# A change to a kernel

A Trainium2 kernel in raw Bass. Each change is traced through the code before it is run; then its result is given, and at the end why.

## The inputs

From the reference program:

~~~python
D_MODEL = 1024
BATCH = 1
SEQ = 256
DEPTH = 4
CTX_LEN = 256
GRID_W = 64
N_MIXERS = 4
QBLOCK = 128
ROPE_THETA = 10000.0
NORM_EPS = 1e-6
LN_EPS = 1e-5
N_MOD = 6
A_HEADS = 16
A_KV_HEADS = 4
A_HEAD_DIM = 64
B_HEADS = 8
B_HEAD_DIM = 64
C_HEADS = 4
C_KEY_DIM = D_MODEL // 2
C_VAL_DIM = D_MODEL
C_GATE_RANK = 16
C_GATE_NORMALIZER = 16.0
C_CHUNK = 64
D_HEADS = 16
D_HEAD_DIM = 64
WIN_R = 8
WIN_C = 16
FF_DIM = 2816
CONV_W = 3
DEEPNORM_ALPHA = (2 * DEPTH) ** 0.25
DEEPNORM_BETA = (8 * DEPTH) ** -0.25
kernel_name = "hybrid_diffusion_interleaved_block"
~~~

The reference program's inputs, by name, type and shape:

~~~text
x: float32 [1, 256, 1024]
c: float32 [1, 1024]
ctx: float32 [1, 256, 1024]
c_ctx: float32 [1024]
mod_w: float32 [4, 1024, 6144]
mod_b: float32 [4, 6144]
ln1_g: float32 [4, 1024]
ln1_b: float32 [4, 1024]
ffn_w_up: float32 [4, 1024, 5632]
ffn_conv_w: float32 [4, 3, 5632]
ffn_conv_b: float32 [4, 5632]
ffn_w_down: float32 [4, 2816, 1024]
ln2_g: float32 [4, 1024]
ln2_b: float32 [4, 1024]
a_w_qkv: float32 [1, 1024, 1536]
a_q_norm: float32 [1, 64]
a_k_norm: float32 [1, 64]
a_w_o: float32 [1, 1024, 1024]
b_w_qkv: float32 [1, 1024, 3072]
b_lambda_q1: float32 [1, 64]
b_lambda_k1: float32 [1, 64]
b_lambda_q2: float32 [1, 64]
b_lambda_k2: float32 [1, 64]
b_subln: float32 [1, 128]
b_w_o: float32 [1, 1024, 1024]
c_w_in: float32 [1, 1024, 3104]
c_w_gate_fwd: float32 [1, 16, 512]
c_b_gate_fwd: float32 [1, 512]
c_w_gate_bwd: float32 [1, 16, 512]
c_b_gate_bwd: float32 [1, 512]
c_norm: float32 [1, 256]
c_w_o: float32 [1, 1024, 1024]
d_w_qkv: float32 [1, 1024, 3072]
d_rpb: float32 [1, 16, 15, 31]
d_w_o: float32 [1, 1024, 1024]
~~~

## The kernel

This version passes the check below. Parts that the changes do not touch are left out, as marked.

~~~python
import functools
import math
from collections import namedtuple
from contextlib import ExitStack
import numpy as np
import concourse.bass as bass
import concourse.mybir as mybir
f32, f32r = mybir.dt.float32, mybir.dt.float32r
ACT, ALU = mybir.ActivationFunctionType, mybir.AluOpType
AX = mybir.AxisListType.X
P = 128
D, DEPTH = 1024, 4
CTX, LAT = 256, 256
T = CTX + LAT
DT = D // P
FF = 2816
FT = FF // P
GRID_W = 64
# ... lines 19 to 27 left out
R_LAYER = 256
# ... lines 29 to 35 stand in the diff
MAPS, TURN = 5, 3
SLAB = 1024
NB = 512
# ... lines 39 to 45 left out
def constants():
# ... lines 47 to 58 left out
    pair = i % 32
# ... lines 60 to 67 stand in the diff
    window = np.tile(np.where(col_in, 0.0, -1e30).astype(np.float32)[::-1], (2, 1))
# ... lines 69 to 72 left out
class Count:
    def __init__(self, sem):
        self.sem, self.n = sem, 0
    def up(self, ins, by=1):
# ... lines 77 to 86 stand in the diff
    return [m for m in range(48) if 4 + m * (2 * FT - 4) // 48 == 2 * j + k] if i + 1 < layers else []
def qkv_tiles(i):
    return list(range(8, 16)) + list(range(8)) if i == 3 else list(range(16))
Event = namedtuple("Event", "dt cols part last")
def halves(st):
    return [slice(CTX, T)] if st // 2 == DEPTH - 1 else [slice(0, CTX), slice(CTX, T)]
def make_events(st):
    if len(halves(st)) == 1:
        return [Event(dt, halves(st)[0], None, dt == DT - 1) for dt in range(DT)]
    whole = 4 if st % 2 == 0 else 7
# ... lines 97 to 163 stand in the diff
        def place(name, shape, dt=f32, at=None):
            size = int(np.prod(shape[1:])) * mybir.dt.size(dt)
            offset = top[0] if at is None else at[0]
            (top if at is None else at)[0] += (size + 63) // 64 * 64
            return nc.alloc_sbuf_tensor_at(name, list(shape), dt, offset=offset)
        xn = place("xn", [P, DT, T])
        h_hi, h_lo = place("h_hi", [P, DT, T], f32r), place("h_lo", [P, DT, T], f32r)
        raw = [place(f"slab_raw{s}", [P, SLAB]) for s in range(SLOTS)]
        whi = [place(f"slab_hi{s}", [P, SLAB], f32r) for s in range(SLOTS)]
        wlo = [place(f"slab_lo{s}", [P, SLAB], f32r) for s in range(SLOTS)]
        swap_at, rotary_at = [top[0] + 4 * K_SWAP], [top[0] + 4 * K_COS]
        cst = place("cst", [P, K_N])
# ... lines 176 to 178 left out
        prm = place("prm", [P, DEPTH * R_LAYER])
        k_endT, scores = place("k_endT", [P, CH], at=prm_at), place("scores", [P, CH], at=prm_at)
        modT = [place(f"modT{s}", [P, N_MOD * DT, 2]) for s in range(2)]
# ... lines 182 to 192 stand in the diff
        res_t = [place(f"res_t{s}", [P, T], at=work) for s in range(2)]
# ... lines 194 to 204 left out
        at = [arena]
# ... lines 206 to 208 left out
        at = [arena]
        g_hi, g_lo = place("g_hi", [P, FT, T], f32r, at=at), place("g_lo", [P, FT, T], f32r, at=at)
        hb = [place(f"hb{s}", [P, 2, CTX], at=at) for s in range(2)]
        at = [arena]
# ... lines 213 to 218 left out
        at = [own]
# ... lines 220 to 223 left out
        at = [own]
# ... lines 225 to 227 left out
        at = [own]
        bias = place("bias", [P, D_HEADS, 6 * GRID_W], at=at)
        window = place("window", [P, GRID_W], at=at)
        at = [arena + 4 * (16 * T + 4 * D)]
# ... lines 232 to 247 left out
        at = [arena]
# ... lines 249 to 251 left out
        bank = [nc.alloc_psum_tensor(f"bank{b}", [P, NB], f32) for b in range(8)]
        LN_SUM, LN_SQ, MOD_ACC, MOD_T = bank[4], bank[5], bank[6], bank[7]
        def sem(name):
            return ctx.enter_context(nc.semaphore(name))
        loaded = [sem(f"slab_loaded{s}") for s in range(SLOTS)]
        s_hi, s_lo, s_used = sem("slab_hi_ready"), sem("slab_lo_ready"), sem("slab_used")
# ... lines 258 to 265 stand in the diff
            "residual_added", "sum_added", "squared", "squares_added", "stats_full",
            "mean_ready", "var_ready", "rstd_ready", "centred", "xn_ready"))
        s_cond_z, s_x1 = sem("cond_cleared"), sem("latents_modulated")
        s_x0, s_part, s_res = sem("input_turned"), sem("context_projected"), sem("context_residual_scaled")
        s_hf = sem("h_modulated")
        s_hhi, s_hlo = sem("h_hi_ready"), sem("h_lo_ready")
        s_tap1, s_tap2, s_silu, s_gmul, s_ghi, s_glo = (sem(n) for n in (
            "conv_centre_tap", "conv_left_tap", "silu_done", "gated", "g_hi_ready", "g_lo_ready"))
        s_dve, s_act = sem("dve_step"), sem("act_step")
        s_kd, s_window = sem("keys_doubled"), sem("bias_masked")
        s_lam_p, s_lam_d, s_lam_e, s_gains = (sem(n) for n in (
            "lambda_products", "lambda_dots", "lambda_exps", "gains_ready"))
        s_outf, s_outt, s_outv, s_out = sem("out_scaled"), sem("out_transposed"), sem("out_copied"), sem("out_stored")
        att = {}
        for i in (0, 1, 3):
            att[i] = {n: sem(f"{n}_{i}") for n in (
                "qk_ready", "swapped", "score_full", "biased", "context_copied", "negmax", "exped", "p_ready", "p_turned",
                "pt_ready", "pv_full", "o_hi", "o_lo")}
            if i < 2:
                att[i].update({n: sem(f"{n}_{i}") for n in ("squared_h", "ss_full", "rs_ready", "o_normed")})
        att[2] = {n: sem(f"gla_{n}") for n in (
# ... lines 287 to 289 left out
        block = ctx.enter_context(nc.Block())
# ... lines 291 to 297 stand in the diff
            return [s for s in ((0, slice(0, CTX)), (1, slice(CTX, T))) if s[1].start < c.stop and c.start < s[1].stop]
        events = [make_events(st) for st in range(2 * layers)]
        def slab_range(st, e):
            i, ev = st // 2, events[st][e]
            if st % 2 == 0:
                return at_slab["wo", i][ev.dt], at_slab["wo", i][ev.dt] + 1
            return at_slab["down", i][ev.dt], at_slab["down", i][ev.dt] + 3
# ... lines 305 to 324 left out
        def gain(st):
# ... lines 326 to 329 left out
            return prm[:, r:r + DT], prm[:, r + DT:r + 2 * DT]
        def mod(st, which):
# ... lines 332 to 340 stand in the diff
            if kind == "v":
                _, name, c, q = s
                return a[name][0, 4 * q * P:(4 * q + 4) * P, c:c + 256].rearrange("(k p) c -> p k c", p=P), 4
            if kind == "up":
                _, i, c = s
# ... lines 346 to 353 stand in the diff
            n = (A_HEADS, B_HEADS, 0, D_HEADS)[i]
# ... lines 355 to 372 left out
        def half(ap, l, right_half):
# ... lines 374 to 376 left out
        def _(sp):
# ... lines 378 to 399 stand in the diff
                    if table < 12:
                        par, r = table // 6, table % 6
                        sp.dma_start(bias[64 * par:64 * par + 64, :, GRID_W * r:GRID_W * r + GRID_W],
# ... lines 403 to 410 stand in the diff
        @block.scalar
        def _(act):
            step = Count(s_act)
            act.dma_start(small_row[:], a["small"]).then_inc(s_small, 16)
            rounded = [0]
            def split(n):
                if n >= n_slabs:
# ... lines 418 to 429 stand in the diff
            def modulate(st, p, pr):
# ... lines 431 to 465 left out
            def scaled(st, fg, e):
# ... lines 467 to 480 left out
                ins.then_inc(s_res if ev.part == 0 else s_free["act"], 1)
            def residual(st, fg):
# ... lines 483 to 485 left out
                whole = sum(x.part is None for x in ev)
                for e in range(whole):
                    splits_to(slab_range(st, e)[1] - 1 + AHEAD)
# ... lines 489 to 496 stand in the diff
                    return
                end = slab_range(st, len(ev) - 1)[1]
                for e in range(whole, DT):
                    splits_to(min(slab_range(st, e)[1] - 1 + AHEAD, end - 1))
# ... lines 501 to 538 left out
            def qkv_norm_rope(n, fg):
# ... lines 540 to 545 left out
                for ft in range(10):
# ... lines 547 to 549 left out
                    act.wait_ge(s_used, n)
                    if ft >= 2:
                        act.wait_ge(S["ss_full"], ft - 1)
# ... lines 553 to 561 stand in the diff
                    n += 1
# ... lines 563 to 569 left out
            def qkv_plain(i, n, fg):
                S = att[i]
                for ft in range(16):
# ... lines 573 to 576 left out
                    dst = qk[:, tile, :]
# ... lines 578 to 585 left out
            def attention(i):
                S, U = att[i], attention_units(i)
# ... lines 588 to 598 left out
                for u in range(len(U) + TURN + 7):
# ... lines 600 to 614 left out
                    if 0 <= u - TURN < len(U):
# ... lines 616 to 622 left out
                        slot, block = (w // 2 % 2, w % 2) if i == 1 else (2 * (w // 4 % 2) + w % 2, w // 2 % 2)
# ... lines 624 to 626 left out
                    if i == 1:
                        for stage, lag in enumerate((TURN + 3, TURN + 5, TURN + 6)):
# ... lines 629 to 638 left out
                            else:
# ... lines 640 to 646 stand in the diff
                        act.wait_ge(S["pv_full"], pv_count(w + 1))
                        if i == 0:
                            nc.scalar.activation(h_hi[:, o, :], bank[6 + o % 2][:], ACT.Copy).then_inc(S["o_hi"], 1)
                        else:
                            nc.scalar.activation(h_hi[:, o, c].rearrange("p (r c) -> p r c", c=GRID_W),
                                                 mirrored(bank[6 + o % 2][:, c]), ACT.Copy).then_inc(S["o_hi"], 1)
# ... lines 653 to 738 left out
            def gla():
# ... lines 740 to 762 left out
                for w in range(C_ITEMS):
# ... lines 764 to 775 left out
                    if w % 4 == 3:
# ... lines 777 to 805 stand in the diff
                if i == 0:
# ... lines 807 to 821 left out
                def round_product(j):
                    act.wait_ge(s_gmul, FT * i + 1 + j)
                    nc.scalar.activation(g_hi[:, j, c], g32[j % 2][:, c], ACT.Copy).then_inc(s_ghi, 1)
                for j in range(FT):
                    u = j % 2
                    for k in range(2):
                        n = at_slab["up", i][2 * j + k]
                        splits_to(n + AHEAD)
                        act.wait_ge(s_used, n + 1)
                        tile = FT * k + j
                        nc.scalar.activation(
                            conv[k][u][:, c], bank[(fg + 2 * j + k) % 4][:, c], ACT.Identity,
# ... lines 834 to 841 stand in the diff
                        round_product(j - 1)
                round_product(FT - 1)
                residual(st + 1, start["down", i][1])
            for k in range(DT):
                act.wait_ge(s_xn, n_steps(2 * layers, 0, k // 2) + 1)
# ... lines 847 to 850 left out
        def _(dve):
# ... lines 852 to 855 left out
            rounded = [0]
            def split(n):
                if n >= n_slabs:
# ... lines 859 to 877 stand in the diff
                to = modT[i % 2][:].rearrange("p (g b) s -> p g b s", b=4)
                bias_b = prm[:, R_LAYER * i:R_LAYER * i + N_MOD * DT].rearrange("p (g b) -> p g b", b=4)
                for s in range(2):
                    ins = nc.vector.tensor_tensor(to[:, g0:g1, :, s], of[:, g0:g1, :, s], bias_b[:, g0:g1, :], ALU.add)
# ... lines 882 to 922 left out
            def add(st, fg, e):
                ev = events[st][e]
                if ev.part == 0:
                    dve.wait_ge(s_res, context_events_before(st, e) + 1)
                else:
                    dve.wait_ge(s_free["act"], freed[fg + ev.dt][1])
                nc.vector.scalar_tensor_tensor(xn[:, ev.dt, ev.cols], xn[:, ev.dt, ev.cols],
                                               coef[st % 2][:, 4, ev.dt:ev.dt + 1], res_t[e % 2][:, ev.cols],
                                               ALU.mult, ALU.add).then_inc(s_y, 1)
            def add_square(st, e):
# ... lines 933 to 938 left out
                nc.vector.tensor_tensor(acc_q[:, ev.cols], acc_q[:, ev.cols], sq[e % 2][:, ev.cols],
                                        ALU.add).then_inc(s_qsum, 1)
            def residual(st, fg):
# ... lines 942 to 945 left out
                for e in range(whole):
                    splits_to(slab_range(st, e)[1] - 1 + AHEAD)
                    add(st, fg, e)
                    if e:
                        add_square(st, e - 1)
                    if e == 1 and st % 2 and i + 1 < layers:
# ... lines 952 to 963 stand in the diff
                end = slab_range(st, len(ev) - 1)[1]
                for e in range(whole, DT):
                    splits_to(min(slab_range(st, e)[1] - 1 + AHEAD, end - 1))
                    add(st, fg, e)
# ... lines 968 to 1017 left out
            def rope(S, ft, ps, tmp):
# ... lines 1019 to 1023 left out
                nc.vector.tensor_tensor(qk[:, ft, CTX:T], qk[:, ft, CTX:T], tmp[:], ALU.add).then_inc(S["qk_ready"], 1)
            def qkv_norm_rope(n, fg):
# ... lines 1026 to 1031 left out
                for ft in range(10):
                    if ft:
                        split(n + AHEAD)
                    n += 1
                    if ft >= 1:
# ... lines 1037 to 1046 stand in the diff
                v_out(n, fg + 10, 1)
# ... lines 1048 to 1061 left out
            def attention(i):
                S, U = att[i], attention_units(i)
# ... lines 1064 to 1076 left out
                for u in range(len(U) + TURN + 7):
# ... lines 1078 to 1093 left out
                    if 0 <= w < len(U):
# ... lines 1095 to 1103 left out
                        else:
# ... lines 1105 to 1107 left out
                            nc.vector.scalar_tensor_tensor(p1[w % MAPS][:, 0:nk], p2[w % MAPS][:, 0:nk],
                                                           stat[:, 5, w:w + 1], p1[w % MAPS][:, 0:nk],
                                                           ALU.mult, ALU.add).then_inc(S["p_ready"], 1)
                    w = u - TURN - 5
                    if i == 1 and 0 <= w < len(U) and w % per_o == per_o - 1:
                        o = w // per_o
                        dve.wait_ge(S["rs_ready"], o + 1)
                        if o:
# ... lines 1116 to 1122 stand in the diff
                        dve.wait_ge(S["o_hi"], o + 1)
                        lo, source, hi = h_lo[:, o, c], (o32 if i == 1 else bank[6 + o % 2])[:, c], h_hi[:, o, c].bitcast(f32)
                        if i == 3:
                            rows_of = "p (r c) -> p r c"
                            lo, source, hi = lo.rearrange(rows_of, c=GRID_W), mirrored(source), hi.rearrange(rows_of, c=GRID_W)
                        nc.vector.tensor_tensor(lo, source, hi, ALU.subtract).then_inc(S["o_lo"], 1)
# ... lines 1129 to 1257 left out
                head_lo(C_HEADS - 1)
# ... lines 1259 to 1289 stand in the diff
            dve.wait_ge(s_x0, DT)
            for pr in range(PAIRS):
                if pr:
                    dve.wait_ge(s_hlo, h_steps(0, 1, pr - 1) + 1)
                for k in range(2 * pr, 2 * pr + 2):
# ... lines 1295 to 1303 stand in the diff
                if i == 0:
# ... lines 1305 to 1314 left out
                def round_rest(j):
                    dve.wait_ge(s_ghi, FT * i + 1 + j)
                    nc.vector.tensor_tensor(g_lo[:, j, c], g32[j % 2][:, c], g_hi[:, j, c].bitcast(f32),
                                            ALU.subtract).then_inc(s_glo, 1)
                for j in range(FT):
                    u = j % 2
                    for k in range(2):
                        group = 2 * j + k
                        splits_to(at_slab["up", i][group] + AHEAD)
                        dve.wait_ge(s_tap1, 2 * FT * i + group + 1)
                        w = R_LAYER * i + R_CW + FT * k + j
                        runs = "p (s t) -> p s t"
                        ps = bank[(fg + group) % 4][:, c].rearrange(runs, t=LAT)
                        dst = conv[k][u][:, c].rearrange(runs, t=LAT)
                        nc.vector.scalar_tensor_tensor(dst[:, :, 1:LAT], ps[:, :, 0:LAT - 1], prm[:, w:w + 1],
                                                       dst[:, :, 1:LAT], ALU.mult, ALU.add).then_inc(s_tap2, 1)
                        dve.wait_ge(s_tap2, 2 * FT * i + group + 1)
# ... lines 1332 to 1345 stand in the diff
            for q in range(4):
                dve.wait_ge(s_outt, q + 1)
                nc.vector.tensor_copy(out_tok[:, q // 2, NB * (q % 2):NB * (q % 2) + NB], bank[q][:]).then_inc(s_outv, 1)
        @block.gpsimd
        def _(pool):
            def add(st, e):
                ev = events[st][e]
                pool.wait_ge(s_y, events_before(st, e) + 1)
                if e == 0:
                    nc.gpsimd.tensor_copy(acc_s[:, ev.cols], xn[:, 0, ev.cols]).then_inc(s_sum, 1)
                else:
                    pool.wait_ge(s_sum, sums_before(st, e))
                    nc.gpsimd.tensor_tensor(acc_s[:, ev.cols], acc_s[:, ev.cols], xn[:, ev.dt, ev.cols],
                                            ALU.add).then_inc(s_sum, 1)
# ... lines 1360 to 1452 left out
        def _(pe):
# ... lines 1454 to 1459 left out
            def split_ready(n):
                pe.wait_ge(s_hi, n + 1)
                pe.wait_ge(s_lo, n + 1)
# ... lines 1463 to 1495 left out
            def group_free(fg):
# ... lines 1497 to 1513 stand in the diff
                    pe.wait_ge(s_mod_in, part)
                for b in range(4):
                    ins = mm(MOD_T[:, 2 * GROUPS * b:2 * GROUPS * (b + 1)], mod_row[:, b * P:(b + 1) * P], sel,
# ... lines 1517 to 1550 left out
            def qkv_norm_rope(n, fg):
# ... lines 1552 to 1562 left out
                for ft in range(10):
                    if ft == 0:
                        split_ready(n + 1)
                        for k in range(DT):
                            if k % 2 == 0:
                                pe.wait_ge(s_hlo, h_steps(0, 1, k // 2) + 1)
                            for j in range(2):
                                slot, wc = (n + j) % SLOTS, slice(k * P, (k + 1) * P)
                                ins = three(bank[(fg + j) % 4][:], whi[slot][:, wc], wlo[slot][:, wc], h_hi[:, k, :],
                                            h_lo[:, k, :], k == 0, k == DT - 1)
                                if k == DT - 1:
                                    ins.then_inc(s_used, 1)
                    elif ft >= 2:
                        group_free(fg + ft)
                        project(n, bank[(fg + ft) % 4], h_hi, h_lo, slice(0, T), done=s_used)
                    n += 1
                    if ft:
                        squares(ft - 1)
# ... lines 1581 to 1588 stand in the diff
            def qkv_plain(i, n, fg):
# ... lines 1590 to 1599 left out
            def turn(S, ft, fg):
                pe.wait_ge(s_free["act"], freed[fg + ft][1])
# ... lines 1602 to 1604 left out
            def attention(i):
                S, U = att[i], attention_units(i)
# ... lines 1607 to 1635 left out
                for u in range(-1, len(U) + TURN + 4):
# ... lines 1637 to 1640 left out
                    if 0 <= w < len(U):
# ... lines 1642 to 1647 left out
                            ins = nc.tensor.transpose(pb[:, kt * P:kt * P + P], p1[w % MAPS][:, kt * P:kt * P + P], ident)
# ... lines 1649 to 1655 stand in the diff
                        o = w // per_o
# ... lines 1657 to 1664 left out
                    if i != 1 and 0 <= w < len(U) and w % 4 == 2:
                        quad = w // 4
                        hd, s, _ = U[4 * quad]
# ... lines 1668 to 1791 left out
            pe.wait_ge(s_cond, 32)
# ... lines 1793 to 1802 stand in the diff
                    pe.wait_ge(s_rows, 16)
                    for b in range(2):
                        for r in range(4):
                            ins = nc.tensor.transpose(bank[2 + b][:, r * P:r * P + P], rows[:, 4 * b + r, :], ident)
                        ins.then_inc(s_rows_t, 1)
                if g in (1, 2):
                    pe.wait_ge(s_tok, 32)
                    for k in range(4 * g - 4, 4 * g):
                        if k >= 2:
                            pe.wait_ge(s_x0, k - 1)
# ... lines 1813 to 1816 left out
            for i in range(layers):
# ... lines 1818 to 1828 left out
                def out_project(e, done):
                    ev = events[st][e]
                    first = att[i]["o_lo"]
                    project(at_slab["wo", i][ev.dt], bank[(fg + ev.dt) % 4], h_hi, h_lo, ev.cols, done=done,
                            ready=(lambda k: (first, k + 1)) if e == 0 else None)
                whole = sum(ev.part is None for ev in events[st])
# ... lines 1835 to 1844 stand in the diff
                        out_project(e, s_part)
# ... lines 1846 to 1861 left out
                for j in range(FT):
                    for k in range(2):
                        n = at_slab["up", i][2 * j + k]
                        if j >= (2 if whole < DT else 1):
# ... lines 1866 to 1873 stand in the diff
                    project(at_slab["down", i][dt] + q, bank[(fg + dt) % 4], g_hi, g_lo, cc, k0, nk, q == 0, q == 2,
# ... lines 1875 to 1912 left out
    table = _np.concatenate(per_layer, 0)
# ... lines 1914 to 1935 left out
~~~

## The check

Each version is built for the chip and then run in the instruction-level simulator with its race detector on. The run must end, and the outputs must be finite and agree with the reference within bounds. A version can fail by a data race, a semaphore race, a deadlock, NaN or inf, wrong values, a read of memory that it has not written, or a refusal by the build. The simulator fills memory that was never written with NaN and refuses most reads of bytes that still belong to an earlier tile.

## Change 1, to the kernel above

~~~diff
--- before.py
+++ after.py
@@ -29,7 +29,8 @@
 K_ID, K_ONES, K_SWAP, K_HEAD, K_COS, K_SIN, K_EPS, K_MEAN, K_SEL = 0, 128, 256, 384, 512, 768, 1024, 1032, 1160
 K_N = 1184
 GROUPS = 12
-MOD_ROWS = 4 * GROUPS
+TILE = 32
+MOD_LAG = 2
 SLOTS = 4
 AHEAD = SLOTS - 1
 PAIRS = DT // 2
@@ -60,8 +61,9 @@
     k[:, K_COS:K_COS + LAT] = np.cos(ang).T[pair]
     k[:, K_SIN:K_SIN + LAT] = np.sin(ang).T[pair] * np.where(i % HD < 32, -1.0, 1.0)[:, None]
     k[:, K_EPS], k[:, K_EPS + 1], k[:, K_EPS + 2] = NORM_EPS, LN_EPS, 1.0
-    for r in range(MOD_ROWS):
-        k[r, K_SEL + r // 2] = 1.0
+    for j in range(P // TILE):
+        for r in range(2 * GROUPS):
+            k[TILE * j + r, K_SEL + r] = 1.0
     cq = np.arange(GRID_W)
     c0 = np.clip(cq - WIN_C // 2, 0, GRID_W - WIN_C)
     col_in = (cq[None, :] >= c0[:, None]) & (cq[None, :] < c0[:, None] + WIN_C)
@@ -77,10 +79,15 @@
         ins.then_inc(self.sem, by)
         self.n += by
         return self.n
+def mod_groups(part):
+    return ((0, 0, 4), (0, 4, 9), (0, 9, 12))[part] if part < 3 else (part - 2, 0, GROUPS)
+def mod_items(part):
+    i, g0, g1 = mod_groups(part)
+    return [(i, g, h, q) for h in range(2) for g in range(g0, g1) for q in range(2)]
 def mods_after(phase, tile):
     if phase == "qkv":
         return (range(0), range(0, 4))[tile] if tile < 2 else range(2 * tile, 2 * tile + 2)
-    return range(20 + 3 * tile, 23 + 3 * tile) if tile < 4 else range(0)
+    return range(3 * tile, 3 * tile + 3) if tile < 4 else range(0)
 def mod_events(i, part):
     return part + 1 if i == 0 else i + 3
 def mods_in_up(i, j, k, layers):
@@ -97,67 +104,84 @@
     return [Event(dt, slice(0, T), None, False) for dt in range(whole)] + [
         Event(dt, c, part, dt == DT - 1) for part, c in enumerate(halves(st)) for dt in range(whole, DT)]
 def make_plan(layers):
-    slabs, owner, start, at = [], [], {}, {}
-    def mod_group(layer, g):
-        slabs.extend(("mod", layer, g, q) for q in range(4))
-    start["mod"] = (0, 0)
-    for g in range(4):
-        mod_group(0, g)
+    slabs, owner, mods, order, start, at = [], [], [], [], {}, {}
+    later = []
+    def add(slab):
+        order.append(("dense", len(slabs)))
+        slabs.append(slab)
+        while later and later[0][0] <= len(slabs):
+            order.append(("mod", later.pop(0)[1]))
+    def add_mods(part, which):
+        for m in which:
+            later.append((len(slabs) + MOD_LAG, len(mods)))
+            mods.append(mod_items(part)[m])
+    for m in range(16):
+        order.append(("mod", m))
+        mods.append(mod_items(0)[m])
     for i in range(layers):
         start["qkv", i] = (len(slabs), len(owner))
         if i == 0:
             for ft in range(10):
-                slabs.append(("f", "a_w_qkv", ft * P, 0, 8))
+                add(("f", "a_w_qkv", ft * P, 0, 8))
                 owner.append("dve")
-                slabs.extend(("mod", 0, 4 + m // 4, m % 4) for m in mods_after("qkv", ft))
-            slabs.extend(("v", "a_w_qkv", 1280, q) for q in range(2))
+                add_mods(1, mods_after("qkv", ft))
+            for q in range(2):
+                add(("v", "a_w_qkv", 1280, q))
             owner += ["dve"] * 2
         elif i == 1 or i == 3:
             name = "b_w_qkv" if i == 1 else "d_w_qkv"
             for ft in qkv_tiles(i):
-                slabs.append(("f", name, ft * P, 0, 8))
+                add(("f", name, ft * P, 0, 8))
                 owner.append("act")
             for g in range(4):
-                slabs.extend(("v", name, 2048 + 256 * g, q) for q in range(2))
+                for q in range(2):
+                    add(("v", name, 2048 + 256 * g, q))
                 owner += ["dve"] * 2
         else:
             for ft in range(16):
-                slabs.append(("f", "c_w_in", (2048 + ft * P) if ft < 8 else (ft - 8) * P, 0, 8))
+                add(("f", "c_w_in", (2048 + ft * P) if ft < 8 else (ft - 8) * P, 0, 8))
                 owner.append("act")
             for g in range(4):
-                slabs.extend(("v", "c_w_in", 1024 + 256 * g, q) for q in range(2))
+                for q in range(2):
+                    add(("v", "c_w_in", 1024 + 256 * g, q))
                 owner += ["dve"] * 2
         start["wo", i] = (len(slabs), len(owner))
         at["wo", i] = []
         for dt in range(DT):
             at["wo", i].append(len(slabs))
-            slabs.append(("f", "abcd"[i] + "_w_o", dt * P, 0, 8))
+            add(("f", "abcd"[i] + "_w_o", dt * P, 0, 8))
             owner.append("act")
             if i == 0:
-                slabs.extend(("mod", 0, 4 + m // 4, m % 4) for m in mods_after("wo", dt))
+                add_mods(2, mods_after("wo", dt))
         start["up", i] = (len(slabs), len(owner))
         at["up", i] = []
         for j in range(FT):
             for k in range(2):
                 at["up", i].append(len(slabs))
-                slabs.append(("up", i, FF * k + j * P))
+                add(("up", i, FF * k + j * P))
                 owner.append("dve")
-                slabs.extend(("mod", i + 1, m // 4, m % 4) for m in mods_in_up(i, j, k, layers))
+                add_mods(i + 3, mods_in_up(i, j, k, layers))
         start["down", i] = (len(slabs), len(owner))
         at["down", i] = []
         for dt in range(DT):
             at["down", i].append(len(slabs))
             for k0, nk in ((0, 8), (8, 8), (16, 6)):
-                slabs.append(("down", i, dt * P, k0, nk))
+                add(("down", i, dt * P, k0, nk))
             owner.append("act")
     freed, seen = [], {"act": 0, "dve": 0}
     for e in owner:
         seen[e] += 1
         freed.append((e, seen[e]))
-    return slabs, freed, start, at
+    return slabs, freed, mods, order, start, at
 def build_program(nc, a, layers=DEPTH, probe=None):
-    slabs, freed, start, at_slab = make_plan(layers)
+    slabs, freed, mods, order, start, at_slab = make_plan(layers)
     n_slabs = len(slabs)
+    place_of = {entry: place for place, entry in enumerate(order)}
+    def raw_slot(kind, n):
+        place = place_of[kind, n]
+        return place % SLOTS, 16 * (place // SLOTS + 1)
+    def mods_before(part):
+        return sum(len(mod_items(p)) for p in range(part))
     ctx = ExitStack()
     with ctx:
         top = [(nc.sbuf_base + 63) // 64 * 64]
@@ -182,11 +206,11 @@
         coef = [place(f"coef{s}", [P, 6, DT]) for s in range(2)]
         unit_gb = place("unit_gb", [P, 2, DT])
         mod_row_at = [top[0]]
-        mod_row = place("mod_row", [MOD_ROWS, NB])
+        mod_row = place("mod_row", [P, NB])
         w_gate = place("w_gate", [48, C_KEY], at=mod_row_at)
-        cond = place("cond", [P, 2, DT])
-        cond_wide = place("cond_wide", [P, DT * MOD_ROWS + MOD_ROWS - 4], f32r)
-        cond4 = cond_wide[:, MOD_ROWS - 4:].rearrange("p (k c) -> p k c", c=MOD_ROWS)
+        cond_pad = 2 * (GROUPS - 1)
+        cond_wide = place("cond_wide", [P, cond_pad + TILE * DT])
+        cond = cond_wide[:, cond_pad:].rearrange("p (k c) -> p k c", c=TILE)
         small = place("small", [P, 32])
         mean, rstd = place("mean", [P, T]), place("rstd", [P, T])
         work = [top[0]]
@@ -258,8 +282,9 @@
         s_free = {"act": sem("group_freed_act"), "dve": sem("group_freed_dve")}
         s_cst, s_cond, s_tok, s_rows, s_small, s_bias_in = (sem(n) for n in (
             "consts_in", "cond_in", "tokens_in", "rows_in", "small_in", "bias_in"))
-        s_cond_t, s_cond_a, s_cond_v, s_rows_t, s_rows_v, s_tok_t = (sem(n) for n in (
-            "cond_transposed", "cond_act", "cond_split", "rows_transposed", "rows_copied", "tokens_transposed"))
+        s_cond_t, s_cond_a, s_rows_t, s_rows_v, s_tok_t = (sem(n) for n in (
+            "cond_transposed", "cond_act", "rows_transposed", "rows_copied", "tokens_transposed"))
+        s_mod_used = sem("mod_slab_used")
         s_mod_row, s_mod_t, s_mod_in, s_coef = (sem(n) for n in (
             "mod_row_copied", "mod_transposed", "mod_evacuated", "coefficients_ready"))
         s_y, s_sum, s_sqd, s_qsum, s_stats, s_mean, s_var, s_rstd, s_cen, s_xn = (sem(n) for n in (
@@ -291,7 +316,7 @@
         ident, swap, ones, heads, average = (cst[:, c:c + P] for c in (K_ID, K_SWAP, K_ONES, K_HEAD, K_MEAN))
         cos, sin = cst[:, K_COS:K_COS + LAT], cst[:, K_SIN:K_SIN + LAT]
         eps_norm, eps_ln, one = (cst[:, K_EPS + c:K_EPS + c + 1] for c in range(3))
-        sel = cst[0:MOD_ROWS, K_SEL:K_SEL + 2 * GROUPS]
+        sel = cst[:, K_SEL:K_SEL + 2 * GROUPS]
         def cols(i, part):
             return slice(CTX, T) if i == DEPTH - 1 and part == "tail" else slice(0, T)
         def segs(c):
@@ -332,9 +357,6 @@
             return (3 * (st % 2) + which) * DT
         def src(s):
             kind = s[0]
-            if kind == "mod":
-                _, i, g, q = s
-                return a["mod_w"][i, 2 * q * P:(2 * q + 2) * P, g * NB:(g + 1) * NB].rearrange("(k p) c -> p k c", p=P), 2
             if kind == "f":
                 _, name, c, k0, nk = s
                 return a[name][0, k0 * P:(k0 + nk) * P, c:c + P].rearrange("(k p) c -> p k c", p=P), nk
@@ -346,8 +368,12 @@
                 return a["ffn_w_up"][i, :, c:c + P].rearrange("(k p) c -> p k c", p=P), 8
             _, i, c, k0, nk = s
             return a["ffn_w_down"][i, k0 * P:(k0 + nk) * P, c:c + P].rearrange("(k p) c -> p k c", p=P), nk
+        def mod_source(m):
+            i, g, h, q = mods[m]
+            c = NB * g + NB // 2 * h
+            return a["mod_w"][i, 4 * q * P:4 * (q + 1) * P, c:c + NB // 2].rearrange("(k p) c -> p k c", p=P)
         def width(s):
-            return {"mod": SLAB, "v": SLAB, "up": SLAB}.get(s[0]) or s[4] * P
+            return {"v": SLAB, "up": SLAB}.get(s[0]) or s[4] * P
         def mirrored(ap):
             return ap.rearrange("p (r c) -> p r c", c=GRID_W)[:, :, ::-1]
         def attention_units(i):
@@ -378,22 +404,31 @@
             sp.dma_start(cst[:], a["k_const"]).then_inc(s_cst, 16)
             sp.dma_start(cond_row[0:DT, :], a["c_ctx"].rearrange("(k p) -> k p", p=P)).then_inc(s_cond, 16)
             sp.dma_start(cond_row[DT:2 * DT, :], a["c"][0].rearrange("(k p) -> k p", p=P)).then_inc(s_cond, 16)
-            def load(n):
-                source, nk = src(slabs[n])
-                if n >= SLOTS:
-                    sp.wait_ge(s_hi, n - SLOTS + 1)
-                    sp.wait_ge(s_lo, n - SLOTS + 1)
-                dst = raw[n % SLOTS][:, 0:width(slabs[n])].rearrange("p (k c) -> p k c", k=nk)
-                sp.dma_start(dst, source).then_inc(loaded[n % SLOTS], 16)
-            n = 0
-            while n < n_slabs:
-                if n == 4:
+            def load(place):
+                kind, n = order[place]
+                if place >= SLOTS:
+                    before, m = order[place - SLOTS]
+                    if before == "mod":
+                        sp.wait_ge(s_mod_used, m + 1)
+                    else:
+                        sp.wait_ge(s_hi, m + 1)
+                        sp.wait_ge(s_lo, m + 1)
+                if kind == "mod":
+                    source, nk, w = mod_source(n), 4, SLAB
+                else:
+                    (source, nk), w = src(slabs[n]), width(slabs[n])
+                slot, _ = raw_slot(kind, n)
+                dst = raw[slot][:, 0:w].rearrange("p (k c) -> p k c", k=nk)
+                sp.dma_start(dst, source).then_inc(loaded[slot], 16)
+            for place in range(len(order)):
+                if place == 4:
                     sp.dma_start(rows[:], a["rows"].rearrange("(r p) d -> p r d", p=P)).then_inc(s_rows, 16)
-                if n == 6:
+                if place == 6:
                     sp.dma_start(tok[:, 0:2, :], a["ctx"][0].rearrange("(t p) d -> p t d", p=P)).then_inc(s_tok, 16)
-                if n == 8:
+                if place == 8:
                     sp.dma_start(tok[:, 2:4, :], a["x"][0].rearrange("(t p) d -> p t d", p=P)).then_inc(s_tok, 16)
-                table = n - start["qkv", 3][0] - 6
+                kind, n = order[place]
+                table = n - start["qkv", 3][0] - 6 if kind == "dense" else -1
                 if 0 <= table <= 12:
                     if table == 0:
                         sp.wait_ge(s_hlo, h_steps(6, 1, PAIRS - 1) + 1)
@@ -403,8 +438,7 @@
                                      rpb_block((5, 4)[par] + r)).then_inc(s_bias_in, 16)
                     else:
                         sp.dma_start(window[:], a["k_window"]).then_inc(s_bias_in, 16)
-                load(n)
-                n += 1
+                load(place)
             sp.wait_ge(s_outv, 4)
             sp.dma_start(a["out"][0].rearrange("(t p) d -> p t d", p=P), out_tok[:]).then_inc(s_out, 16)
             sp.wait_ge(s_out, 16)
@@ -418,12 +452,12 @@
                     return
                 assert n == rounded[0]
                 rounded[0] = n + 1
-                slot = n % SLOTS
-                act.wait_ge(loaded[slot], 16 * (n // SLOTS + 1))
+                slot, (of, filled) = n % SLOTS, raw_slot("dense", n)
+                act.wait_ge(loaded[of], filled)
                 if n >= SLOTS:
                     act.wait_ge(s_used, n - SLOTS + 1)
                 w = width(slabs[n])
-                nc.scalar.activation(whi[slot][:, 0:w], raw[slot][:, 0:w], ACT.Copy).then_inc(s_hi, 1)
+                nc.scalar.activation(whi[slot][:, 0:w], raw[of][:, 0:w], ACT.Copy).then_inc(s_hi, 1)
             def splits_to(n):
                 while rounded[0] <= min(n, n_slabs - 1):
                     split(rounded[0])
@@ -489,8 +523,6 @@
                     if e:
                         square(st, e - 1)
                     scaled(st, fg, e)
-                    for m in mods_after("wo", e) if st == 0 else ():
-                        splits_to(rounded[0])
                 if len(halves(st)) == 1:
                     square(st, whole - 1)
                     normaliser(st, 0)
@@ -553,9 +585,6 @@
                     nc.scalar.activation(sqa[ft % 2][:], bank[(fg + ft) % 4][:], ACT.Square).then_inc(S["squared_h"], 1)
                     if ft:
                         roots(ft - 1)
-                    for m in mods_after("qkv", ft):
-                        split(n + AHEAD)
-                        n += 1
                 roots(9)
                 for q in range(2):
                     split(n + AHEAD)
@@ -640,7 +669,7 @@
                                 act.wait_ge(S["o_normed"], o + 1)
                                 nc.scalar.activation(h_hi[:, o, :], o32[:], ACT.Copy).then_inc(S["o_hi"], 1)
                         continue
-                    w = u - TURN - 3
+                    w = u - TURN - 4
                     if 0 <= w < len(U) and w % per_o == per_o - 1:
                         o = w // per_o
                         c = slice(CTX, T) if i == 3 else slice(0, T)
@@ -777,29 +806,23 @@
                         head_squares(w // 4)
                 head_root(C_HEADS - 1)
                 head_hi(C_HEADS - 1)
-            for n in range(AHEAD):
-                split(n)
             act.wait_ge(s_cond_z, 1)
             act.wait_ge(s_cond_t, 1)
-            nc.scalar.activation(cond[:].rearrange("p s k -> p (s k)"), bank[4][:, 0:16], ACT.Silu).then_inc(s_cond_a, 1)
-            act.wait_ge(s_cond_a, 1)
             for s in range(2):
-                ins = nc.scalar.activation(cond4[:, :, 2 * s], cond[:, s, :], ACT.Copy)
+                ins = nc.scalar.activation(cond[:, :, s], bank[4][:, DT * s:DT * s + DT], ACT.Silu)
             ins.then_inc(s_cond_a, 1)
-            for n in range(16):
-                split(n + AHEAD)
-                if n in (6, 7, 10, 11):
-                    for k in range(4 * (n // 4 - 1) + 2 * (n % 2), 4 * (n // 4 - 1) + 2 * (n % 2) + 2):
-                        act.wait_ge(s_tok_t, k + 1)
-                        nc.scalar.activation(xn[:, k, :], bank[k % 2][:], ACT.Copy).then_inc(s_x0, 1)
+            for k in range(DT):
+                act.wait_ge(s_tok_t, k + 1)
+                nc.scalar.activation(xn[:, k, :], bank[k % 2][:], ACT.Copy).then_inc(s_x0, 1)
             act.wait_ge(s_lam_d, 1)
             nc.scalar.activation(small[:, 11:13], bank[5][:, 0:2], ACT.Exp).then_inc(s_lam_e, 1)
             nc.scalar.preload_act_table_set("natural_log_exp_and_others")
             act.wait_ge(s_x0, DT)
+            splits_to(1)
             for pr in range(PAIRS):
                 for p in range(2):
                     modulate(0, p, pr)
-            splits_to(start["qkv", 0][0] + AHEAD)
+            splits_to(AHEAD)
             for i in range(layers):
                 st = 2 * i
                 n, fg = start["qkv", i]
@@ -834,8 +857,6 @@
                             bias=prm[:, R_LAYER * i + R_CB + tile:R_LAYER * i + R_CB + tile + 1],
                             scale=prm[:, R_LAYER * i + R_CW + 2 * FT + tile:R_LAYER * i + R_CW + 2 * FT + tile + 1]
                             ).then_inc(s_tap1, 1)
-                        for m in mods_in_up(i, j, k, layers):
-                            splits_to(rounded[0])
                     act.wait_ge(s_free["dve"], freed[fg + 2 * j][1])
                     nc.scalar.activation(conv[0][u][:, c], conv[0][u][:, c], ACT.Silu).then_inc(s_silu, 1)
                     if j:
@@ -859,19 +880,19 @@
                     return
                 assert n == rounded[0]
                 rounded[0] = n + 1
-                slot = n % SLOTS
+                slot, (of, _) = n % SLOTS, raw_slot("dense", n)
                 dve.wait_ge(s_hi, n + 1)
                 w = width(slabs[n])
-                nc.vector.tensor_tensor(wlo[slot][:, 0:w], raw[slot][:, 0:w], whi[slot][:, 0:w].bitcast(f32),
+                nc.vector.tensor_tensor(wlo[slot][:, 0:w], raw[of][:, 0:w], whi[slot][:, 0:w].bitcast(f32),
                                         ALU.subtract).then_inc(s_lo, 1)
             def splits_to(n):
                 while rounded[0] <= min(n, n_slabs - 1):
                     split(rounded[0])
-            def mod_row_copy(part, n):
-                dve.wait_ge(s_used, n + 1)
+            def mod_row_copy(part):
+                dve.wait_ge(s_mod_used, mods_before(part + 1))
                 if part:
                     dve.wait_ge(s_mod_t, part)
-                nc.vector.tensor_copy(mod_row[:], MOD_ACC[0:MOD_ROWS, :]).then_inc(s_mod_row, 1)
+                nc.vector.tensor_copy(mod_row[:], MOD_ACC[:]).then_inc(s_mod_row, 1)
             def mod_evacuate(i, g0, g1, part):
                 dve.wait_ge(s_mod_t, part + 1)
                 of = MOD_T[:, 0:N_MOD * DT * 2].rearrange("p (b g s) -> p g b s", b=4, s=2)
@@ -952,12 +973,8 @@
                         mod_evacuate(i + 1, 0, GROUPS, i + 3)
                     if e == 2 and st % 2 and i + 1 < layers:
                         coefficients(st + 1, mod_events(i + 1, 0))
-                    n = slab_range(st, e)[1]
-                    for m in mods_after("wo", e) if st == 0 else ():
-                        splits_to(rounded[0])
-                        n += 1
                     if st == 0 and e == 3:
-                        mod_row_copy(2, n - 1)
+                        mod_row_copy(2)
                 if len(halves(st)) == 1:
                     variance(st, 0)
                     return
@@ -1037,10 +1054,7 @@
                         norm(ft - 1)
                     if ft >= 2:
                         rope(S, ft - 2, bank[5][:, 0:LAT], rope_t)
-                    for m in mods_after("qkv", ft):
-                        split(n + AHEAD)
-                        n += 1
-                mod_row_copy(1, n - 1)
+                mod_row_copy(1)
                 norm(9)
                 rope(S, 8, bank[5][:, 0:LAT], rope_t)
                 rope(S, 9, bank[5][:, 0:LAT], rope_t)
@@ -1116,7 +1130,7 @@
                             dve.wait_ge(S["o_lo"], o)
                         nc.vector.scalar_tensor_tensor(o32[:], bank[6 + o % 2][:], small[:, 15:16], rsb[:],
                                                        ALU.mult, ALU.mult).then_inc(S["o_normed"], 1)
-                    w = u - TURN - (6 if i == 1 else 3)
+                    w = u - TURN - (6 if i == 1 else 4)
                     if 0 <= w < len(U) and w % per_o == per_o - 1:
                         o = w // per_o
                         c = slice(CTX, T) if i == 3 else slice(0, T)
@@ -1259,31 +1273,20 @@
             nc.vector.memset(cond_wide[:].bitcast(f32), 0.0).then_inc(s_cond_z, 1)
             nc.vector.memset(unit_gb[:, 0, :], 1.0)
             link(nc.vector.memset(unit_gb[:, 1, :], 0.0))
-            for n in range(AHEAD):
-                split(n)
-            dve.wait_ge(s_cond_a, 2)
-            for s in range(2):
-                ins = nc.vector.tensor_tensor(cond4[:, :, 2 * s + 1], cond[:, s, :],
-                                              cond4[:, :, 2 * s].bitcast(f32), ALU.subtract)
-            ins.then_inc(s_cond_v, 1)
             dve.wait_ge(s_cond_t, 2)
             link(nc.vector.tensor_copy(small[:], bank[5][:, 0:32]))
             nc.vector.tensor_tensor(small[0:HD, 9:10], small[0:HD, 5:6], small[0:HD, 6:7], ALU.mult)
             nc.vector.tensor_tensor(small[0:HD, 10:11], small[0:HD, 7:8], small[0:HD, 8:9], ALU.mult).then_inc(s_lam_p, 1)
             nc.vector.tensor_scalar(small[:, 14:15], small[:, 0:1], SCALE, None, ALU.mult)
             link(nc.vector.tensor_scalar(small[:, 15:16], small[:, 2:3], 1.0 - LAM_INIT, None, ALU.mult))
-            for g in range(4):
-                for q in range(4):
-                    split(4 * g + q + AHEAD)
-                if g == 0:
-                    for b in range(2):
-                        dve.wait_ge(s_rows_t, b + 1)
-                        nc.vector.tensor_copy(prm[:, NB * b:NB * b + NB], bank[2 + b][:]).then_inc(s_rows_v, 1)
+            for b in range(2):
+                dve.wait_ge(s_rows_t, b + 1)
+                nc.vector.tensor_copy(prm[:, NB * b:NB * b + NB], bank[2 + b][:]).then_inc(s_rows_v, 1)
             dve.wait_ge(s_rows_v, 2)
             dve.wait_ge(s_lam_e, 1)
             link(nc.vector.tensor_tensor(small[:, 13:14], small[:, 12:13], small[:, 11:12], ALU.subtract))
             link(nc.vector.tensor_scalar(small[:, 13:14], small[:, 13:14], LAM_INIT, None, ALU.subtract))
-            mod_row_copy(0, 15)
+            mod_row_copy(0)
             mod_evacuate(0, 0, 4, 0)
             coefficients(0, mod_events(0, 0))
             dve.wait_ge(s_coef, 1)
@@ -1295,9 +1298,13 @@
                     ins = nc.vector.tensor_scalar(hb[1][:, k % 2, :], xn[:, k, CTX:T], coef[0][:, 1, k:k + 1],
                                                   coef[0][:, 3, k:k + 1], ALU.mult, ALU.add)
                 ins.then_inc(s_x1, 1)
+                if pr == 0:
+                    split(0)
                 for p in range(2):
                     rest(0, p, pr)
-            splits_to(start["qkv", 0][0] + AHEAD)
+                if pr == 0:
+                    split(1)
+            splits_to(AHEAD)
             for i in range(layers):
                 st = 2 * i
                 n, fg = start["qkv", i]
@@ -1332,14 +1339,12 @@
                         nc.vector.scalar_tensor_tensor(dst[:, :, 0:LAT - 1], ps[:, :, 1:LAT],
                                                        prm[:, 4 * FT + w:4 * FT + w + 1],
                                                        dst[:, :, 0:LAT - 1], ALU.mult, ALU.add).then_inc(s_free["dve"], 1)
-                        for m in mods_in_up(i, j, k, layers):
-                            splits_to(rounded[0])
                     if j:
                         round_rest(j - 1)
                 splits_to(at_slab["down", i][0] - 1 + AHEAD)
                 round_rest(FT - 1)
                 if i + 1 < layers:
-                    mod_row_copy(i + 3, at_slab["down", i][0] - 1)
+                    mod_row_copy(i + 3)
                 residual(st + 1, start["down", i][1])
             for pr in range(PAIRS):
                 scale_xn(2 * layers, 0, pr)
@@ -1497,17 +1502,20 @@
                 if fg >= 4:
                     who, count = freed[fg - 4]
                     pe.wait_ge(s_free[who], count)
-            def mod_slab(n, part, m, first, last):
-                split_ready(n)
-                if first and part:
+            def mod_slab(part, m):
+                n = mods_before(part) + m
+                slot, filled = raw_slot("mod", n)
+                pe.wait_ge(loaded[slot], filled)
+                if m == 0 and part:
                     pe.wait_ge(s_mod_row, part)
-                slot, g, q = n % SLOTS, m // 4, m % 4
-                for k in range(2):
-                    z = MOD_ROWS * (2 * q + k + 1) - 4 * (g + 1)
-                    for half, w in enumerate((whi, wlo)):
-                        ins = mm(MOD_ACC[0:MOD_ROWS, :], cond_wide[:, z:z + MOD_ROWS], w[slot][:, NB * k:NB * k + NB],
-                                 start=first and k == 0 and half == 0, stop=last and k == 1 and half == 1)
-                ins.then_inc(s_used, 1)
+                _, g0, g1 = mod_groups(part)
+                _, g, h, q = mods[n]
+                for j in range(P // TILE):
+                    z = cond_pad - 2 * g + TILE * (4 * q + j)
+                    ins = mm(MOD_ACC[TILE * j:TILE * j + TILE, NB // 2 * h:NB // 2 * h + NB // 2], cond_wide[:, z:z + TILE],
+                             raw[slot][:, NB // 2 * j:NB // 2 * j + NB // 2], start=g == g0 and q == 0,
+                             stop=g == g1 - 1 and q == 1)
+                ins.then_inc(s_mod_used, 1)
             def mod_turn(part):
                 pe.wait_ge(s_mod_row, part + 1)
                 if part:
@@ -1581,8 +1589,7 @@
                     if ft >= 2:
                         turn(ft - 2)
                     for m in mods_after("qkv", ft):
-                        mod_slab(n, 1, 16 + m, m == 0, m == 19)
-                        n += 1
+                        mod_slab(1, m)
                 squares(9)
                 v_project(n, fg + 10, 1, between={1: lambda: turn(8), 3: lambda: turn(9)})
                 mod_turn(1)
@@ -1649,7 +1656,7 @@
                         ins.then_inc(S["p_turned"], 1)
                     if maps == 2:
                         score(u + 1)
-                    w = u - TURN - 2
+                    w = u - TURN - (2 if i == 1 else 3)
                     if i == 1 and 0 <= w < len(U) and w % 2 == 0:
                         p = w // 2
                         hd, s, _ = U[w]
@@ -1793,10 +1800,10 @@
             nc.tensor.transpose(bank[4][:, 0:16], cond_row[:], ident[0:16, 0:16]).then_inc(s_cond_t, 1)
             pe.wait_ge(s_small, 16)
             nc.tensor.transpose(bank[5][:, 0:32], small_row[:], ident[0:32, 0:32]).then_inc(s_cond_t, 1)
-            pe.wait_ge(s_cond_v, 1)
+            pe.wait_ge(s_cond_a, 1)
             for g in range(4):
                 for q in range(4):
-                    mod_slab(4 * g + q, 0, 4 * g + q, g == q == 0, g == q == 3)
+                    mod_slab(0, 4 * g + q)
                 if g == 0:
                     pe.wait_ge(s_lam_p, 1)
                     mm(bank[5][:, 0:2], ones[0:HD, :], small[0:HD, 9:11], start=True, stop=True).then_inc(s_lam_d, 1)
@@ -1835,10 +1842,8 @@
                 for e in range(whole):
                     group_free(fg + e)
                     out_project(e, s_used)
-                    n = at_slab["wo", i][e] + 1
                     for m in mods_after("wo", e) if i == 0 else ():
-                        mod_slab(n, 2, 16 + m, m == 20, m == 31)
-                        n += 1
+                        mod_slab(2, m)
                 if whole < DT:
                     for e in range(whole, DT):
                         group_free(fg + e)
@@ -1866,8 +1871,7 @@
                             group_free(fg + 2 * j + k)
                             project(n, bank[(fg + 2 * j + k) % 4], h_hi, h_lo, c, done=s_used)
                         for m in mods_in_up(i, j, k, layers):
-                            n += 1
-                            mod_slab(n, i + 3, m, m == 0, m == 47)
+                            mod_slab(i + 3, m)
                 fg = start["down", i][1]
                 def down_project(dt, q, cc, done=None):
                     k0, nk = ((0, 8), (8, 8), (16, 6))[q]
~~~

### Trace

**Step 1, the hunks in order.**
- Constants: `MOD_ROWS` goes; `TILE = 32` and `MOD_LAG = 2` arrive. `K_SEL` becomes a 24-wide identity at partitions 0, 32, 64, 96.
- `mod_groups`, `mod_items`: item order is h, g, q. `mods_after("wo")` starts at 0.
- `make_plan`: `slabs` is dense only; `order` interleaves dense and mod loads, with mods two dense slabs late.
- SBUF: `mod_row` [128,512]; `cond_wide` fp32 [128,278]; `cond` becomes a view of it.
- Semaphores: `s_cond_v` goes, `s_mod_used` arrives.
- SP: `load(place)` waits by kind of the previous occupant.
- ACT and DVE: splits cover dense slabs only; mod splits are removed; the prologue is reordered.
- PE: `mod_slab` multiplies raw fp32 in four column tiles of bank 6.
- Attention lag 3→4 (ACT, DVE) and 2→3 (PE), for layers other than 1.

**Step 2, the stationary window.** `cond_pad` = 22 and `z = cond_pad - 2 * g + TILE * (4 * q + j)`. For k = 4q+j, `cond[:, k, s]` sits at 22+32k+s, so it lands at window column 2g+s, 23 at most. The next k lands at 2g+32, outside; the previous one is negative. For g=11, k=0, z = 0; for g=0, k=7, the end is 22+224+32 = 278, the exact width. All other columns are the memset zeros, which ACT orders with `s_cond_z` before its Silu writes. Those take `bank[4][:, 8s:8s+8]`, the transposed rows of `cond_row`. The indexing is right.

**Step 3, weights and reduction.** `mod_source` loads rows 512q to 512q+511 and 256 columns as four blocks, 4 × 256 = 1024 = SLAB. Block j is `raw[slot][:, 256j:256j+256]`, matching k = 4q+j. Each quadrant j holds partial sums in rows 2g+s. `mm(MOD_T..., mod_row[:, b*P...], sel` contracts 128 partitions, and `sel` adds row r of all four tiles into column r = 2g+s, the (g, s) layout that `mod_evacuate` reads. Rows 24 to 31 of each tile are written as zeros and have zero `sel`, so nothing unwritten is read.

**Step 4, accumulation bits.** Does the h=1 start destroy the h=0 sums? `start=g == g0 and q == 0` is true once per h and quadrant. The Trainium skill's PSUM page states that `first_mm` clears bits, not data, over the whole bank in the written quadrants. All h=0 items precede h=1, so columns 0 to 255 never accumulate again. The four j tiles occupy separate quadrants, so no start hits a neighbour's open group. M=32 fills a quadrant exactly.

**Step 5, operand legality.** The stationary operand is fp32 [128,32], the moving one fp32 [128,256], the output fp32 at partitions 0/32/64/96. The TensorE page permits those column positions when output placement matches; its tiling account keeps column tiles sharing a bank apart by partitions. All four use the full 128 rows, so there are no differing row tiles. Both operands are fp32, with no mixed f32r.

**Step 6, raw ring ownership.** Place p uses slot p%4 and count 16·(p//4+1). SP reloads only after `s_mod_used >= m+1`, or `s_hi` and `s_lo` at m+1. The increment rides on j=3; matmuls complete in program order, so j=0 to 2 are done. PE takes mods in list order: 16, 20, 12, then 48 per later layer. Only one DMA per slot semaphore is outstanding. `whi`/`wlo` stay on dense n%4 with `s_used`, which now counts dense slabs only.

**Step 7, deadlock in the prologue.** Places 0–15 are mods, d0 is 16. PE group 0 needs places 0–3, loaded freely; rows are issued before load 4. Tokens are issued before loads 6 and 8, needing only mods up to 3 used, and PE waits for them after mods 4–7. ACT's token copies feed `s_x0`, with no slab wait before them. d0 needs mod 12 used, in PE group 3. ACT splits 0 and 1 after `s_x0`; DVE's `split(0)` needs only that `s_hi`. DVE's `mod_row_copy(0)` waits for 16 uses, which need no DVE split. No cycle.

**Step 8, deadlock in layer-0 qkv.** The order is d0 d1 d2 d3 (16–19), m0–m3 (20–23), d4 24, m4 m5, d5 27, m6 m7, d6 30. m0–m3 need d0–d3 split, which `splits_to(AHEAD)` does without a used slab. ACT and DVE at ft=1 split d4, needing m0. PE reaches m0 after `squares(0)`, fed by ACT's ft=0. d5 needs m3; d6 needs m5, used at PE ft=2, while the split is at ft=3. Last trip: d9 39, m14 m15, d10 42, m16 m17, d11 45, m18 46, m19 47, d12 48. m18 needs d10 split (ft=7), m19 needs m16, and d12 needs m17, used at ft=8. `mod_row_copy(1)` waits for 36 = 16+20.

**Step 9, wo and up.** wo: d12 48, d13, d14 50, three mods 51–53, d15 54, three mods, d16 58, three mods, d17 62, three mods 63–65. ACT at e=1 wants d16, whose place waits for d15's split and, through SP order, for the first three mods used at PE e=0. At e=3, mods 63–65 need the three used at e=2. `mod_row_copy(2)` waits for 48.
In up, group g has one or two mods from group 4 on, loaded after dense g+2. ACT's split of dense g+3 needs at worst mods of g−1 used. PE reaches those without ACT's group g. The last mods (group 43) follow the second down slab, needing only splits or mods already reachable; ACT's group 42 and 43 trips split those down slabs. `later` is then empty.

**Step 10, removed waits.** `s_cond_v` is replaced by `pe.wait_ge(s_cond_a, 1)`, set by the second of two FIFO ACT writes. Bank 4's Silu read precedes that. `prm` copies still precede `s_rows_v`, and PE writes banks 2 and 3 only after dense splits by the same DVE queue. Bank 6 rewrite: `s_mod_row >= part`; `mod_row` rewrite: `s_mod_t >= part`.

**Step 11, attention lag.** PE's value product for quad q moves from u = 4q+4+TURN to 4q+5+TURN. The two-quad slots are reused at unit 4q+8, still later. ACT and DVE collect from 4q+7+TURN, after it. Largest PE u is len+TURN+3; the last needed is len−2+TURN+3. ACT and DVE need len−1+TURN+4, below len+TURN+6. Some slot waits are in left-out lines.

**Step 12, weighing.** No fault was found. The riskiest new access is PE reading raw slots directly while SP refills them, closed by `sp.wait_ge(s_mod_used, m + 1)` and `pe.wait_ge(loaded[slot], filled)`. What remains open is any hidden use of removed names and the unseen `mm` helper. Forecast: the version should pass.

Verdict before the run: it passes the check (chance of passing: 84 in 100).

### Result

The version passed the check. It also gave the right result on a Trainium2 chip.

## Why change 1 passed

A near version deadlocked:

~~~text
DeadlockException: Deadlock detected!
simulate(): machine quiescent with 26 timeline(s) still parked — deadlock:
  core 0 I-10973: parked on SemWait { wait: SyncWait { sync_type: semaphore, id: 125, ant_name: Some("residual_added"), wait_mode: sem_ge_imm, wait_value: Some(1), wait_reg: None }, receive_overhead_ns: 35 }
  core 0 I-12397: parked on SemWait { wait: SyncWait { sync_type: semaphore, id: 174, ant_name: Some("squared_h_0"), wait_mode: sem_ge_imm, wait_value: Some(1), wait_reg: None }, receive_overhead_ns: 29 }
[cut]
~~~

From that version to this one:

~~~diff
--- before.py
+++ after.py
@@ -31,4 +31,5 @@
 GROUPS = 12
 TILE = 32
+MOD_LAG = 2
 SLOTS = 4
 AHEAD = SLOTS - 1
@@ -105,12 +106,17 @@
 def make_plan(layers):
     slabs, owner, mods, order, start, at = [], [], [], [], {}, {}
+    later = []
     def add(slab):
         order.append(("dense", len(slabs)))
         slabs.append(slab)
+        while later and later[0][0] <= len(slabs):
+            order.append(("mod", later.pop(0)[1]))
     def add_mods(part, which):
         for m in which:
-            order.append(("mod", len(mods)))
+            later.append((len(slabs) + MOD_LAG, len(mods)))
             mods.append(mod_items(part)[m])
-    add_mods(0, range(16))
+    for m in range(16):
+        order.append(("mod", m))
+        mods.append(mod_items(0)[m])
     for i in range(layers):
         start["qkv", i] = (len(slabs), len(owner))
@@ -844,5 +850,5 @@
                     for k in range(2):
                         n = at_slab["up", i][2 * j + k]
-                        splits_to(n + AHEAD - 1)
+                        splits_to(n + AHEAD)
                         act.wait_ge(s_used, n + 1)
                         tile = FT * k + j
@@ -852,5 +858,4 @@
                             scale=prm[:, R_LAYER * i + R_CW + 2 * FT + tile:R_LAYER * i + R_CW + 2 * FT + tile + 1]
                             ).then_inc(s_tap1, 1)
-                        splits_to(n + AHEAD)
                     act.wait_ge(s_free["dve"], freed[fg + 2 * j][1])
                     nc.scalar.activation(conv[0][u][:, c], conv[0][u][:, c], ACT.Silu).then_inc(s_silu, 1)
@@ -1323,5 +1328,5 @@
                     for k in range(2):
                         group = 2 * j + k
-                        splits_to(at_slab["up", i][group] + AHEAD - 1)
+                        splits_to(at_slab["up", i][group] + AHEAD)
                         dve.wait_ge(s_tap1, 2 * FT * i + group + 1)
                         w = R_LAYER * i + R_CW + FT * k + j
@@ -1335,5 +1340,4 @@
                                                        prm[:, 4 * FT + w:4 * FT + w + 1],
                                                        dst[:, :, 0:LAT - 1], ALU.mult, ALU.add).then_inc(s_free["dve"], 1)
-                        splits_to(at_slab["up", i][group] + AHEAD)
                     if j:
                         round_rest(j - 1)
~~~

The change could most easily have broken in the raw-slot ring at layer 0. ACT runs `splits_to(AHEAD)`, dense slabs 0 to 3, before its first `qkv` tile, while PE reaches the first `mod_slab(1, m)` only after `squares(0)`. Loads go out in `order`, and SP waits for the occupant four places earlier.

The near version appended mod loads at once: d0 16, d1 17, m0 to m3 at 18 to 21, d2 at 22. Load 22 waits for m0 to be used (`sp.wait_ge(s_mod_used, m + 1)`). ACT waits for d2 inside `splits_to(AHEAD)`, so it never squares tile 0, and PE never reaches m0. The message fits: a wait for `squared_h_0` at 1, likely PE's in `squares(0)`. The wait for `residual_added` at 1 is likely Pool's, downstream. Only two of 26 parked timelines are printed.

`later.append((len(slabs) + MOD_LAG, len(mods)))` with `MOD_LAG = 2` releases m0 to m3 after d3: d0 to d3 take 16 to 19, the mods 20 to 23. d0 to d3 then load after prologue mods 12 to 15 alone. The rule comes from the code: in an in-order ring, no load needed before a consumer's first step may sit behind a slot which is freed, by that consumer or another engine, only after that step.

The trace in hindsight. The forecast was right. Step 8 decided it: with d0 to d3 at 16 to 19 and m0 to m3 at 20 to 23, `splits_to(AHEAD)` needs no layer-0 `qkv` mod used. Its later places, recounted to d12 at 48, hold, as do the 36 uses and step 9's places 51 to 65.

Step 9 has one inexact clause: "ACT's group 42 and 43 trips split those down slabs". With `n + AHEAD`, group 41 splits the first down slab, 42 the second, 43 the third; the conclusion stands.

Step 12 named the raw-slot refill as the riskiest access; the near failure was load order, closed in step 8. The result settles its doubt about removed names and `mm`. Step 11's collection point rests on `per_o`, which is left out.

To carry over. When two kinds of load share one in-order slot ring, number the places and check that every load prefetched before a consumer's first step avoids waiting, directly or through an earlier load, for a slot that is freed, by this consumer or another engine, only after that step.
